# Windowed attention and gated linear attention with output projection and layer normalization

A Trainium2 kernel in Tile, and a series of changes to it. Each change is traced through the code, then its result is given.

The kernel walks 76 projection jobs, 38 for each half of 512 tokens; each job multiplies split weights (`wh`, `wl`) by split inputs (`xh`, `xl`) on TensorE and evacuates the PSUM accumulator into windowed attention, gated linear attention or gating code. Some steps that need several jobs' results are queued in `pending` and run by `run_later` one or more jobs afterwards, and gated outputs are stored to the DRAM tiles `yd`. Between jobs, sums of `w_out` blocks are formed in the DRAM tiles `td` by a plain DMA followed by an accumulating DMA. The output projection then uses seven block products instead of eight, with `y_part` and `w_part` supplying the operands and `collect` combining PSUM sums into `pre`, before `norm` applies the layer normalization. Tile tracks the accesses to every tile and generates the semaphore waits, while `order` adds scheduling edges only.

## The inputs

The reference program's inputs, by name, type and shape:

~~~text
x: float32 [1, 1024, 2048]
w_in: float32 [1, 2048, 5392]
w_gk_up: float32 [1, 16, 512]
b_gk: float32 [1, 512]
attn_sinks: float32 [1, 16]
gla_norm_w: float32 [1, 256]
w_out: float32 [1, 2048, 2048]
ln_g: float32 [1, 2048]
ln_b: float32 [1, 2048]
~~~

## The kernel

This version passes the check below.

~~~python
import numpy as np
from contextlib import ExitStack
import concourse.bass as bass
from concourse import mybir
from concourse._compat import with_exitstack
F32 = mybir.dt.float32
F32R = mybir.dt.float32r
I32 = mybir.dt.int32
AF = mybir.ActivationFunctionType
ALU = mybir.AluOpType
AX = mybir.AxisListType
PSUM = bass.MemoryType.PSUM
DRAM = bass.MemoryType.DRAM
P = 128
S = 1024
D = 2048
T = 512
NB = 4
KT = 16
HA = 16
NH = 4
RANK = 16
ALPHA = 2.0 ** 0.25
NEG = -1e30
LN_EPS = 1e-5
RMS_EPS = 1e-5
E_QA, E_KA, E_VA, E_ZA, E_QG, E_KG, E_ZG = 0, 8, 9, 10, 18, 22, 26
C_ID, C_MQ, C_MK, C_MC, C_LV = 0, 128, 256, 384, 512
LEVELS = [0, 1, 2, 4, 8, 16]
C_DUP = C_LV + 32 * len(LEVELS)
C_N = C_DUP + 1
ORDER = [
    "K V q0 k0 v0 a0 z0 a1 z1 g0 h0 a2 z2 q1 k1 v1 a3 z3 g1 h1 a4 z4 q2 k2 v2 a5 z5 g2 h2 a6 z6 q3 k3 v3 a7 z7 g3 h3",
    "K V q0 k0 v0 a0 z0 a1 z1 g0 h0 a2 z2 q1 k1 v1 a3 z3 g1 h1 a4 z4 q2 k2 v2 a5 z5 g2 h2 a6 z6 q3 k3 v3 a7 z7 g3 h3",
]
def constants():
    c = np.zeros((P, C_N), np.float32)
    i = np.arange(P)
    c[:, C_ID:C_ID + P] = np.eye(P)
    c[:, C_MQ:C_MQ + P] = i[None, :] > i[:, None]
    c[:, C_MK:C_MK + P] = i[:, None] > i[None, :]
    c[:, C_MC:C_MC + P] = i[:, None] <= i[None, :]
    j, q = (i % 32)[:, None], np.arange(32)[None, :]
    for n, h in enumerate(LEVELS):
        if h == 0:
            m = j == q
        else:
            m = (j // (2 * h) == q // (2 * h)) & (j % (2 * h) < h) & (q % (2 * h) >= h)
        c[:, C_LV + 32 * n:C_LV + 32 * n + 32] = m
    c[:, C_DUP] = -1.0 * (i % 32 >= RANK)
    return c
def rope_tables():
    half = 32
    inv = np.float32(1.0) / (np.float32(10000.0) ** (np.arange(half, dtype=np.float32) * np.float32(2.0) / np.float32(64)))
    ang = np.arange(S, dtype=np.float32)[None, :] * inv.astype(np.float32)[:, None]
    cos, sin = np.cos(ang).astype(np.float32), np.sin(ang).astype(np.float32)
    return np.tile(cos, (4, 1)), np.concatenate([-sin, sin, -sin, sin], 0)
@with_exitstack
def build(ctx: ExitStack, tc, xT, xr, w_e, w_v, w_gk, w_up, b_gk, cos_d, sin_d, cst_d, sinks, wn_d, w_out, g_d, b_d, out):
    nc = tc.nc
    V, A, G, PE, SP = nc.vector, nc.scalar, nc.gpsimd, nc.tensor, nc.sync
    raw_p = ctx.enter_context(tc.tile_pool(name="raw", bufs=4))
    w_p = ctx.enter_context(tc.tile_pool(name="wsp", bufs=8))
    x_p = ctx.enter_context(tc.tile_pool(name="xsp", bufs=16))
    dr_p = ctx.enter_context(tc.tile_pool(name="ydram", bufs=1, space=DRAM))
    mm = ctx.enter_context(tc.tile_pool(name="mm", bufs=3, space=PSUM))
    side = ExitStack()
    cp = side.enter_context(tc.tile_pool(name="cp", bufs=1))
    ap = side.enter_context(tc.tile_pool(name="ap", bufs=1))
    so = side.enter_context(tc.tile_pool(name="so", bufs=1, space=PSUM))
    sd = side.enter_context(tc.tile_pool(name="sd", bufs=3, space=PSUM))
    x0 = ExitStack()
    x0_p = x0.enter_context(tc.tile_pool(name="x0", bufs=8))
    def load(src, pool=None, pieces=1, ahead=2000):
        r = (pool or raw_p).tile([P, 2, 512], F32, name="raw", tag="raw")
        v = src.rearrange("p (u c) -> p u c", u=2)
        with tc.high_priority(ahead):
            for i in range(pieces):
                u = slice(2 * i // pieces, 2 * (i + 1) // pieces)
                ins = SP.dma_start(r[:, u], v[:, u])
                if ahead == 0:
                    tc.keep_in_program_order(ins)
        return [r[:, 0], r[:, 1]]
    def split(src, pool, tag):
        hi = pool.tile([P, 512], F32R, name=tag + "h", tag=tag + "h")
        lo = pool.tile([P, 512], F32R, name=tag + "l", tag=tag + "l")
        with tc.high_priority():
            A.copy(hi, src)
            V.tensor_tensor(lo, src, hi.bitcast(F32), ALU.subtract)
        return hi, lo
    def load_split(src, pool, tag, ahead=2000):
        out = []
        for i in range(src.shape[-1] // 1024):
            out += [split(u, pool, tag) for u in load(src[:, 1024 * i:1024 * i + 1024], ahead=ahead)]
        return out
    cst = cp.tile([P, C_N], F32, name="cst")
    ident = cst[:, C_ID:C_ID + P]
    wuph = cp.tile([P, 512], F32R, name="wuph")
    wupl = cp.tile([P, 512], F32R, name="wupl")
    bgk = cp.tile([P, NH], F32, name="bgk")
    sink = cp.tile([P, HA], F32, name="sink")
    wn = cp.tile([P, 2], F32, name="wn")
    nsink = cp.tile([P, HA], F32, name="nsink")
    wnh = cp.tile([P, 2], F32, name="wnh")
    neg = cp.tile([P, P], F32, name="neg")
    one = cp.tile([P, 1], F32, name="one")
    mhalf = cp.tile([P, 2], F32, name="mhalf")
    def load_consts():
        wup = x0_p.tile([P, 512], F32, name="wup", bufs=1)
        for t, src in ((cst, cst_d), (wup, w_up), (bgk, b_gk), (sink, sinks), (wn, wn_d)):
            tc.keep_in_program_order(SP.dma_start(t, src))
        V.tensor_scalar(nsink, sink, -1.0, None, ALU.mult)
        V.tensor_scalar(wnh, wn, 0.5, None, ALU.mult)
        A.copy(wuph, wup)
        V.tensor_tensor(wupl, wup, wuph.bitcast(F32), ALU.subtract)
        G.memset(neg, NEG)
        G.memset(one, 1.0)
        G.memset(mhalf, -0.5)
    kh = [cp.tile([P, 640], F32R, name=f"kh{g}") for g in range(2)]
    kl = [cp.tile([P, 640], F32R, name=f"kl{g}") for g in range(2)]
    vt = cp.tile([P, 5, P], F32, name="vt")
    st = [cp.tile([P, 256], F32, name=f"state{h}") for h in range(NH)]
    acc_a = cp.tile([P, NB, 32], F32, name="acc_a")
    G.memset(acc_a, 0.0)
    ah = cp.tile([P, NB, P], F32R, name="ah")
    G.tensor_copy(ah, acc_a.rearrange('p c i -> p (c i)').unsqueeze(1).to_broadcast([P, NB, P]))
    al = cp.tile([P, NB, P], F32R, name="al")
    G.tensor_copy(al, acc_a.rearrange('p c i -> p (c i)').unsqueeze(1).to_broadcast([P, NB, P]))
    td = {(i, f, q): dr_p.tile([P, 4 * T], F32, name=f"td{i}{f}{q}") for i in (4, 5, 6, 7) for f in range(2) for q in range(2)}
    ys_d = dr_p.tile([P, 8 * T], F32, name="ysum")
    yd = [[dr_p.tile([P, 4 * T], F32, name=f"yd{H}_{q}") for q in range(4)] for H in range(2)]
    job_head = [None]
    def main_f(ws, xs):
        accs = [mm.tile([P, T], F32, name="acc", tag="mm") for _ in ws]
        for k in range(KT):
            xh, xl = xs[k]
            c = slice((k % 4) * P, (k % 4) * P + P)
            for acc, w in zip(accs, ws):
                wh, wl = w[k // 4]
                first = PE.matmul(acc, wh[:, c], xh, start=(k == 0), stop=False)
                job_head[0] = first if k == 0 else job_head[0]
                PE.matmul(acc, wh[:, c], xl, start=False, stop=False)
                PE.matmul(acc, wl[:, c], xh, start=False, stop=(k == KT - 1))
        return accs
    def main_v(w, xs):
        acc = [mm.tile([P, 2, 256], F32, name="accv", tag="mm") for _ in range(2)]
        for k in range(KT):
            wh, wl = w[k // 2]
            c = slice((k % 2) * 256, (k % 2) * 256 + 256)
            xh, xl = xs[k]
            for tb in range(NB):
                o = acc[tb // 2][:, tb % 2]
                t = slice(tb * P, tb * P + P)
                first = PE.matmul(o, xh[:, t], wh[:, c], start=(k == 0 and tb % 2 == 0), stop=False, skip_group_check=True)
                job_head[0] = first if k == 0 else job_head[0]
                PE.matmul(o, xh[:, t], wl[:, c], start=False, stop=False, skip_group_check=True)
                PE.matmul(o, xl[:, t], wh[:, c], start=False, stop=(k == KT - 1), skip_group_check=True)
        return acc
    def silu2(acc, pool, tag, bufs):
        t = pool.tile([P, T], F32, name=tag, tag=tag, bufs=bufs)
        A.activation(t, acc, AF.Tanh, scale=0.5)
        V.scalar_tensor_tensor(t, t, 1.0, acc, ALU.add, ALU.mult)
        return t
    def rope(acc, tabs):
        cos, sin = tabs
        q = ap.tile([P, T], F32, name="rq", tag="rq")
        A.copy(q, acc)
        sw = ap.tile([P, T], F32, name="rs", tag="rs")
        for a in range(4):
            b = a ^ 1
            SP.dma_start(sw[32 * a:32 * a + 32], q[32 * b:32 * b + 32])
        V.tensor_tensor(q, q, cos, ALU.mult)
        G.tensor_tensor(sw, sw, sin, ALU.mult)
        V.tensor_tensor(q, q, sw, ALU.add)
        return q
    def keys(acc, tabs, H):
        r = rope(acc, tabs)
        for g in range(2):
            a, b = slice(64 * g, 64 * g + 64), slice(64 * (1 - g), 64 * (1 - g) + 64)
            if H:
                for t in (kh[g], kl[g]):
                    V.tensor_copy(t[:, 0:P], t[:, T:T + P].bitcast(F32))
            A.copy(kh[g][a, P:], r[a])
            A.copy(kh[g][b, P:], r[a])
            V.tensor_tensor(kl[g][a, P:], r[a], kh[g][a, P:].bitcast(F32), ALU.subtract)
            V.tensor_tensor(kl[g][b, P:], r[a], kh[g][a, P:].bitcast(F32), ALU.subtract)
    def values(acc, H):
        v = ap.tile([P, T], F32, name="va", tag="rq")
        A.copy(v, acc)
        if H:
            V.tensor_copy(vt[:, 0], vt[:, NB])
        pt = sd.tile([P, NB, P], F32, name="vtp", tag="sd")
        for n in range(NB):
            PE.transpose(pt[:, n], v[:, n * P:n * P + P], ident)
        A.copy(vt[:, 1:], pt)
    def attention(t, acc, tabs, H):
        g = t // 4
        r = rope(acc, tabs)
        qs = []
        for u in range(2):
            q = ap.tile([P, T], F32R, name=f"qs{u}", tag=f"qs{u}")
            a, b = slice(64 * u, 64 * u + 64), slice(64 * (1 - u), 64 * (1 - u) + 64)
            A.copy(q[a], r[a])
            V.tensor_tensor(q[b], r[a], q[a].bitcast(F32), ALU.subtract)
            qs.append(q)
        mq = cst[:, C_MQ:C_MQ + P].bitcast(I32)
        masks = cst[:, C_MK:C_MK + 2 * P].rearrange("p (h q) -> p h q", h=2).unsqueeze(1).to_broadcast([P, NB, 2, P])
        po = so.tile([P, T], F32, name="po", tag="po")
        pms = []
        for u in range(2):
            hd = 2 * t + u
            s = ap.tile([P, NB, P], F32, name="s", tag=f"s{u}")
            for pb in range(2):
                ps = sd.tile([P, 2, 256], F32, name="ps", tag="sd")
                for i in range(2):
                    n = 2 * pb + i
                    first = H == 0 and n == 0
                    o = ps[:, i, P:] if first else ps[:, i]
                    c = slice(n * P + (P if first else 0), n * P + 2 * P)
                    q = qs[u][:, n * P:n * P + P]
                    PE.matmul(o, q, kh[g][:, c], start=True, stop=False)
                    PE.matmul(o, q, kl[g][:, c], start=False, stop=True)
                d = s[:, 2 * pb:2 * pb + 2]
                A.copy(d, ps[:, :, P:])
                if H == 0 and pb == 0:
                    V.copy_predicated(d[:, 0], mq, neg)
                    V.copy_predicated(d[:, 1], mq, ps[:, 1, :P])
                else:
                    V.copy_predicated(d, mq.unsqueeze(1).to_broadcast([P, 2, P]), ps[:, :, :P])
            nm = ap.tile([P, NB], F32, name="nm", tag="nm", bufs=2)
            es = ap.tile([P, NB], F32, name="es", tag="es", bufs=2)
            sm = ap.tile([P, NB], F32, name="sm", tag="sm", bufs=2)
            V.tensor_reduce(nm, s, AX.X, ALU.max)
            V.tensor_scalar(nm, nm, -0.125, nsink[:, hd:hd + 1], ALU.mult, ALU.min)
            A.activation(es, nm, AF.Exp, bias=sink[:, hd:hd + 1])
            for n in range(NB):
                A.activation(s[:, n], s[:, n], AF.Exp, bias=nm[:, n:n + 1], scale=0.125, accum_out=sm[:, n:n + 1])
            V.tensor_tensor(sm, sm, es, ALU.add)
            V.reciprocal(sm, sm)
            G.tensor_tensor(s, s, sm.unsqueeze(2).to_broadcast([P, NB, P]), ALU.mult)
            pt = sd.tile([P, NB, P], F32, name="pt", tag="sd")
            for n in range(NB):
                PE.transpose(pt[:, n], s[:, n], ident)
            pm = ap.tile([P, NB, 2, P], F32, name="pm", tag=f"pm{u}")
            V.tensor_tensor(pm, pt.unsqueeze(2).to_broadcast([P, NB, 2, P]), masks, ALU.mult)
            pms.append(pm.rearrange("p n h q -> p (n h q)"))
        heads = []
        for j in range(-1 if H else 0, NB):
            for u in range(2):
                a, b = max(j * P, 0), min((j + 2) * P, T)
                a2, b2 = max((2 * j + 1) * P, 0), min((2 * j + 3) * P, 2 * T)
                x = PE.matmul(po[64 * u:64 * u + 64, a:b], vt[:, j + 1, 64 * g:64 * g + 64], pms[u][:, a2:b2], start=(len(heads) < 2), stop=(j == NB - 1), skip_group_check=True)
                if len(heads) < 2:
                    heads.append(x)
                else:
                    order(x, heads[u])
        return po
    def store_y(y, H, f):
        SP.dma_start(yd[H][f // 4][:, (f % 4) * T:(f % 4 + 1) * T], y)
    def attention_out(t, po, acc, H):
        sz = silu2(acc, ap, "sza", 1)
        V.scalar_tensor_tensor(sz, po, 0.5, sz, ALU.mult, ALU.mult)
        store_y(sz, H, t)
    def low_rank(acc, wgk, k, r):
        u = k % 4
        PE.matmul(acc[32 * u:32 * u + 32], wgk[:, 32 * k:32 * k + 32], r, start=(k < 4), stop=(k >= 12), tile_position=(0, 32 * u), skip_group_check=True)
    def diag(t, h, nb):
        return bass.AP(t.tensor, t.offset, [list(t.ap[0]), [2 * h, nb], [T + h, 2], [1, h]])
    def planes(t, h, nb):
        return bass.AP(t.tensor, t.offset, [list(t.ap[0]), [2 * h, nb], [h, 2], [1, h]])
    def totals(t, h, nb):
        return bass.AP(t.tensor, t.offset + T + 2 * h - 1, [list(t.ap[0]), [2 * h, nb], [-h, 2], [0, h]])
    def decays(hd, lr):
        dd = gp.tile([P, 2, T], F32, name="dd", tag="dd")
        G.memset(dd[:, 0], 0.0)
        ps = sd.tile([P, T], F32, name="gk", tag="sd")
        PE.matmul(ps, wuph[:, hd * P:hd * P + P], lr, start=True, stop=False)
        PE.matmul(ps, wupl[:, hd * P:hd * P + P], lr, start=False, stop=True)
        e = gp.tile([P, T], F32, name="ge", tag="w", bufs=4)
        A.activation(e, ps, AF.Abs, bias=bgk[:, hd:hd + 1])
        A.activation(e, e, AF.Exp, scale=-1.0)
        A.activation(e, e, AF.Ln, bias=one)
        V.tensor_scalar(dd[:, 1], ps, bgk[:, hd:hd + 1], 0.0, ALU.add, ALU.min)
        G.tensor_tensor(dd[:, 1], dd[:, 1], e, ALU.subtract)
        return dd
    def level_operand(kq, dd, h):
        nb = T // (2 * h)
        w = gp.tile([P, T], F32, name="w", tag="w", bufs=4)
        A.activation(planes(w, h, nb), diag(dd, h, nb), AF.Exp, scale=1.0 / 16.0)
        V.tensor_tensor(planes(w, h, nb), diag(kq, h, nb), planes(w, h, nb), ALU.mult)
        V.tensor_tensor(diag(dd, h, nb), diag(dd, h, nb), totals(dd, h, nb), ALU.add)
        return w
    def level_products(kq, w, h):
        left, right = (kq[:, 0], kq[:, 1]) if h == 0 else (w, w)
        m = max(h, 32)
        ps = sd.tile([P, NB, m], F32, name="pa", tag="sd")
        for c in range(NB):
            if h == 64:
                PE.matmul(ps[0:64, c], left[:, c * P:c * P + 64], right[:, c * P + 64:c * P + P], start=True, stop=True)
            elif h == 32:
                for u in range(2):
                    b = c * P + 64 * u
                    PE.matmul(ps[64 * u:64 * u + 32, c], left[:, b:b + 32], right[:, b + 32:b + 64], start=True, stop=True, tile_position=(0, 64 * u))
            else:
                for u in range(4):
                    b = slice(c * P + 32 * u, c * P + 32 * u + 32)
                    PE.matmul(ps[32 * u:32 * u + 32, c], left[:, b], right[:, b], start=True, stop=True, tile_position=(0, 32 * u))
        if h < 32:
            n = LEVELS.index(h)
            mk = cst[:, C_LV + 32 * n:C_LV + 32 * n + 32].bitcast(I32)
            V.copy_predicated(acc_a, mk.unsqueeze(1).to_broadcast([P, NB, 32]), ps)
            return
        for r in range(0, P, 2 * h):
            j, i = slice(r, r + h), slice(r + h, r + 2 * h)
            A.copy(ah[j, :, i], ps[j])
            V.tensor_tensor(al[j, :, i], ps[j], ah[j, :, i].bitcast(F32), ALU.subtract)
    NEAR, FAR = [1, 2, 4, 8], [16, 32, 64]
    def gla_near(kq, ws):
        for h in [0] + NEAR:
            level_products(kq, ws.get(h), h)
    def gla_far(kq, dd, ws):
        for h in FAR:
            level_products(kq, ws[h], h)
        for r in range(0, P, 32):
            b = slice(r, r + 32)
            G.tensor_copy(ah[b, :, b], acc_a[b])
            G.tensor_tensor(al[b, :, b], acc_a[b], ah[b, :, b].bitcast(F32), ALU.subtract)
        A.activation(dd, dd, AF.Exp, scale=1.0 / 16.0)
        V.tensor_tensor(kq, kq, dd, ALU.mult)
        qd = parts_of(kq[:, 1], "qd", [P, T], "w")
        pt = sd.tile([P, NB, P], F32, name="pk", tag="sd")
        for c in range(NB):
            PE.transpose(pt[:, c], kq[:, 0, c * P:c * P + P], ident)
        return parts_of(pt, "kd", [P, NB, P]), qd
    def parts_of(src, name, shape, tag=None):
        hi = gp.tile(shape, F32R, name=name + "h", tag=tag or name + "h", bufs=4 if tag else 1)
        lo = gp.tile(shape, F32R, name=name + "l", tag=tag or name + "l", bufs=4 if tag else 1)
        A.copy(hi, src)
        V.tensor_tensor(lo, src, hi.bitcast(F32), ALU.subtract)
        return hi, lo
    def product3(out, left, right, start, stop):
        (lh, ll), (rh, rl) = left, right
        return [PE.matmul(out, lh, rh, start=start, stop=False, skip_group_check=True),
                PE.matmul(out, lh, rl, start=False, stop=False, skip_group_check=True),
                PE.matmul(out, ll, rh, start=False, stop=stop, skip_group_check=True)]
    def gla_pairs(hd, v, dd, kd, qd, H):
        if H:
            sp = parts_of(st[hd], "sp", [P, 256])
        for pr in range(2):
            on = gp.tile([P, 2, 256], F32, name="on", tag="on", bufs=2)
            po = so.tile([P, 2, 256], F32, name="pg", tag="pg")
            ss = gp.tile([P, 2], F32, name="ss", tag="ss", bufs=2)
            for i in range(2):
                c = 2 * pr + i
                first, last = H == 0 and c == 0, H == 1 and c == NB - 1
                t = slice(c * P, c * P + P)
                vc = [x[:, c] for x in v]
                a = product3(po[:, i], (ah[:, c], al[:, c]), vc, i == 0, first)
                if i == 0:
                    head = a.pop(0)
                if not first:
                    a += product3(po[:, i], [x[:, t] for x in qd], sp, False, True)
                for x in a:
                    order(x, head)
                if not last:
                    pk = sd.tile([P, 256], F32, name="pkv", tag="sd")
                    product3(pk, [x[:, c] for x in kd], vc, True, True)
                    if first:
                        V.tensor_copy(st[hd], pk)
                    else:
                        V.scalar_tensor_tensor(st[hd], st[hd], dd[:, 1, c * P + P - 1:c * P + P], pk, ALU.mult, ALU.add)
                    if c < NB - 1:
                        sp = parts_of(st[hd], "sp", [P, 256])
                A.activation(on[:, i], po[:, i], AF.Square, accum_out=ss[:, i:i + 1])
            rs = rsqrt(gp, ss, 256.0, RMS_EPS, 2)
            for i in range(2):
                V.tensor_scalar(on[:, i], po[:, i], rs[:, i:i + 1], None, ALU.mult)
            yield pr, on
    def order(ins, head):
        with_dep = mybir.DependencyInfo(mybir.DependencyClass.NoSync, mybir.DependencyReason.DATA)
        tc.add_manual_dep(ins.ins, head.ins.name, with_dep, reason="after the bank's first")
        return ins
    def rsqrt(pool, ss, count, eps, n):
        v = pool.tile([P, n], F32, name="rv", tag="rv", bufs=2)
        r = pool.tile([P, n], F32, name="rr", tag="rr", bufs=2)
        q = pool.tile([P, n], F32, name="rt", tag="rt", bufs=2)
        V.tensor_scalar(v, ss, 1.0 / count, eps, ALU.mult, ALU.add)
        G.tensor_tensor(r, v, mh_of(n), ALU.pow)
        V.tensor_tensor(q, r, r, ALU.mult)
        V.tensor_tensor(q, q, v, ALU.mult)
        V.tensor_scalar(q, q, -0.5, 1.5, ALU.mult, ALU.add)
        V.tensor_tensor(r, r, q, ALU.mult)
        return r
    mh = [mhalf]
    def mh_of(n):
        return mh[0][:, :n]
    def gla_out(hd, gen, sz, H):
        for pr, on in gen:
            pt = sd.tile([P, 2, 2, P], F32, name="po", tag="sd")
            for u in range(2):
                for i in range(2):
                    PE.transpose(pt[:, u, i], on[:, i, u * P:u * P + P], ident)
            for u in range(2):
                c = slice(2 * pr * P, 2 * pr * P + 2 * P)
                z = sz[u][:, c].rearrange("p (i q) -> p i q", i=2)
                V.scalar_tensor_tensor(z, pt[:, u], wnh[:, u:u + 1], z, ALU.mult, ALU.mult)
        for u in range(2):
            store_y(sz[u], H, 8 + 2 * hd + u)
    class Job:
        def __init__(self, src, H, kind, evac=None, later=()):
            self.src, self.H, self.kind, self.evac, self.later = src, H, kind, evac, later
    jobs = []
    ctxs = [dict(), dict()]
    def e_job(H, e, evac=None, later=()):
        jobs.append(Job([w_e[e]], H, "f", evac, later))
    def half_jobs(H):
        c = ctxs[H]
        def qa(t):
            def evac(acc):
                c["acc", t] = acc
            def later():
                c["po", t] = attention(t, c.pop(("acc", t)), c["tabs"], H)
            e_job(H, E_QA + t, evac, (None, later))
        def za(t):
            e_job(H, E_ZA + t, lambda acc: attention_out(t, c.pop(("po", t)), acc, H))
        def q_job(hd):
            def evac(acc):
                c["kq", hd] = gp.tile([P, 2, T], F32, name="kq", tag="kq")
                A.mul(c["kq", hd][:, 1], acc, 128.0 ** -0.5)
            e_job(H, E_QG + hd, evac)
        def k_job(hd):
            def evac(acc):
                A.copy(c["kq", hd][:, 0], acc)
                c["dd", hd] = decays(hd, c["lr"])
                c["ws", hd] = {h: level_operand(c["kq", hd], c["dd", hd], h) for h in NEAR}
            e_job(H, E_KG + hd, evac)
        def v_job(hd):
            def evac(acc):
                v = c["v", hd] = [gp.tile([P, NB, 256], F32R, name=f"vg{i}", tag=f"vg{i}") for i in range(2)]
                for i in range(2):
                    o = slice(2 * i, 2 * i + 2)
                    A.copy(v[0][:, o], acc[i])
                    V.tensor_tensor(v[1][:, o], acc[i], v[0][:, o].bitcast(F32), ALU.subtract)
            def near():
                gla_near(c["kq", hd], c["ws", hd])
                c["ws", hd] = {h: level_operand(c["kq", hd], c["dd", hd], h) for h in FAR}
            def far():
                kd, qd = gla_far(c["kq", hd], c["dd", hd], c["ws", hd])
                c["pairs", hd] = gla_pairs(hd, c["v", hd], c["dd", hd], kd, qd, H)
            def pair():
                c.setdefault(("on", hd), []).append(next(c["pairs", hd]))
            jobs.append(Job([w_v[hd][:, :2048], w_v[hd][:, 2048:]], H, "v", evac, (near, far, pair, pair)))
        def zg(hd, u):
            def evac(acc):
                c["sz", hd, u] = silu2(acc, gp, f"szg{u}", 1)
            def later():
                gla_out(hd, c["on", hd], [c["sz", hd, 0], c["sz", hd, 1]], H)
            e_job(H, E_ZG + 2 * hd + u, evac, (None, later) if u else ())
        def ka():
            e_job(H, E_KA, lambda acc: keys(acc, c["tabs"], H))
        def va():
            e_job(H, E_VA, lambda acc: values(acc, H))
        make = {"K": ka, "V": va, "q": q_job, "k": k_job, "v": v_job, "g": lambda hd: zg(hd, 0), "h": lambda hd: zg(hd, 1), "a": qa, "z": za}
        for j in ORDER[H].split():
            make[j[0]](*map(int, j[1:]))
    def load_tabs(H):
        cos = ap.tile([P, T], F32, name="cos", tag="cos")
        sin = ap.tile([P, T], F32, name="sin", tag="sin")
        SP.dma_start(cos, cos_d[:, H * T:(H + 1) * T])
        SP.dma_start(sin, sin_d[:, H * T:(H + 1) * T])
        ctxs[H]["tabs"] = (cos, sin)
    def new_lr(H):
        ctxs[H]["x"] = []
        ctxs[H]["lracc"] = mm.tile([P, T], F32, name="lracc", tag="mm")
    def evac_lr(H):
        acc = ctxs[H].pop("lracc")
        lr = cp.tile([P, T], F32R, name="lr", tag="lr")
        A.copy(lr, acc)
        V.scalar_tensor_tensor(lr, lr.bitcast(F32), cst[:, C_DUP:C_DUP + 1], acc, ALU.mult, ALU.add)
        ctxs[H]["lr"] = lr
    half_jobs(0)
    n0 = len(jobs)
    half_jobs(1)
    n = len(jobs)
    paired = {0, n0 - 2, n0, n - 2}
    parts = {}
    def load_first(srcs):
        rs = [(p or raw_p).tile([P, 2, 512], F32, name="raw", tag="raw") for p in (x0_p, None, None)]
        for u in range(2):
            for r, src in zip(rs, srcs):
                tc.keep_in_program_order(SP.dma_start(r[:, u], src[:, 512 * u:512 * u + 512]))
        return [[r[:, 0], r[:, 1]] for r in rs]
    def begin(H, i):
        c = ctxs[H]
        new_lr(H)
        parts[i], parts[i + 1] = [], []
        xr = []
        if H:
            with tc.high_priority(2000):
                c["wgk"] = cp.tile([P, KT * 32], F32, name="wgk", tag="lr")
                SP.dma_start(c["wgk"], w_gk)
        for q in range(4):
            for j in range(2):
                src = xT[H, q][:, 1024 * j:1024 * j + 1024]
                if H:
                    xr += load(src)
                elif q or j:
                    xr += load(src, x0_p, 1, 0)
                if j == 0 and q % 2 == 0:
                    ws = [jobs[i + n].src[0][:, 512 * q:512 * q + 1024] for n in range(2)]
                    if H or q:
                        wr = [load(w, ahead=2000 * H) for w in ws]
                    else:
                        xr, *wr = load_first([src] + ws)
            for n in range(2):
                parts[i + n].append(split(wr[n][q % 2], w_p, "w"))
            for k in range(4 * q, 4 * q + 4):
                if H:
                    with tc.high_priority():
                        low_rank(c["lracc"], c["wgk"], k, xr[k])
                c["x"].append(split(xr[k], x_p, "x"))
            if H == 0 and q == 1:
                c["wgk"] = cp.tile([P, KT * 32], F32, name="wgk", tag="lr")
                tc.keep_in_program_order(SP.dma_start(c["wgk"], w_gk))
        if H == 0:
            parts[2] = load_split(jobs[2].src[0], w_p, "w", 0)
            load_consts()
        load_tabs(H)
        return xr
    sums = [(i, f, q) for i in (5, 7, 6, 4) for f in range(2) for q in range(2)]
    def sum_begin(i, f, q):
        eg, c = {5: (f, q), 7: (2 + f, q), 6: (2 + f, 2 + q), 4: (f, 2 + q)}[i]
        SP.dma_start(td[i, f, q], w_out[eg, c])
    def sum_end(i, f, q, behind):
        src = {5: w_out[2 + f, q], 7: w_out[2 + f, 2 + q], 6: td[5, f, q], 4: td[6, f, q]}[i]
        order(G.dma_start(td[i, f, q], src, accum_op=ALU.add, max_dma_last_dim=4096), behind)
    def get(i):
        if i not in parts:
            parts[i] = [w for src in jobs[i].src for w in load_split(src, w_p, "w")]
        return parts.pop(i)
    pending = []
    def run_later():
        due = [f for n, f in pending if n == 0]
        pending[:] = [(n - 1, f) for n, f in pending if n > 0]
        for f in due:
            f()
    i, started, ended = 0, 0, 0
    while i < n:
        H = jobs[i].H
        if i in (0, n0):
            xr0 = begin(H, i)
        group = [i, i + 1] if i in paired else [i]
        ws = [get(j) for j in group]
        if jobs[i].kind == "v":
            accs = [main_v(ws[0], ctxs[H]["x"])]
        else:
            accs = main_f(ws, ctxs[H]["x"])
        if i == 0:
            for k in range(KT):
                low_rank(ctxs[0]["lracc"], ctxs[0]["wgk"], k, xr0[k])
        if i in (0, n0):
            evac_lr(H)
        if i == 0:
            x0.close()
            gp = side.enter_context(tc.tile_pool(name="gp", bufs=1, reuse_waits="tile"))
        run_later()
        for j, acc in zip(group, accs):
            if jobs[j].evac:
                jobs[j].evac(acc)
            for at, f in enumerate(jobs[j].later):
                if f and at == 0:
                    f()
                elif f:
                    pending.append((at - 1, f))
        if i > 5 and i % 3 == 0 and started < len(sums):
            sum_begin(*sums[started])
            started += 1
        if i > 8 and i % 3 == 2 and ended < started:
            sum_end(*sums[ended], job_head[0])
            ended += 1
        i += len(group)
    while pending:
        run_later()
    side.close()
    op = ctx.enter_context(tc.tile_pool(name="op", bufs=5, space=PSUM, reuse_waits="tile"))
    lp = ctx.enter_context(tc.tile_pool(name="lp", bufs=1, reuse_waits="tile"))
    r_p = ctx.enter_context(tc.tile_pool(name="res", bufs=2, reuse_waits="tile"))
    pre = [lp.tile([P, D], F32, name=f"pre{tb}") for tb in range(2 * NB)]
    stats = [lp.tile([P, 4, 6], F32, name=f"stats{tb}") for tb in range(2 * NB)]
    gb = lp.tile([P, D], F32, name="gb")
    bb = lp.tile([P, D], F32, name="bb")
    eps = lp.tile([P, 1], F32, name="eps")
    G.memset(eps, LN_EPS)
    def y_raw(h, g, k, tag):
        r = x_p.tile([P, T], F32, name="yr", tag=tag)
        with tc.high_priority(2000):
            SP.dma_start(r, yd[h][2 * g + k // 4][:, (k % 4) * T:(k % 4 + 1) * T])
        return r
    def y_part(i, k):
        kept = ys_d[:, k * T:k * T + T]
        first, *more = {1: ((0, 0),), 2: ((0, 1),), 3: ((0, 1),), 4: ((1, 1),), 5: ((1, 0), (1, 1)),
                        6: ((1, 0), (1, 1), (0, 0)), 7: ((0, 0), (1, 0))}[i]
        a = y_raw(*first, k, "xh")
        if i == 3:
            b = x_p.tile([P, T], F32, name="yr", tag="xl")
            with tc.high_priority(2000):
                SP.dma_start(b, kept)
            G.tensor_tensor(a, a, b, ALU.add)
        for n, (h, g) in enumerate(more):
            b = y_raw(h, g, k, "xl" if n % 2 == 0 else "xh")
            G.tensor_tensor(a, a, b, ALU.subtract)
        if i == 6:
            A.dma_start(kept, a)
        return split(a, x_p, "x")
    def w_part(i, fp, q, pool, tag):
        r = raw_p.tile([P, 2, 512], F32, name="raw", tag="raw")
        with tc.high_priority(2000):
            if i in (1, 2, 3):
                eg, w = {1: (fp, 0), 2: (fp, 2), 3: (2 + fp, 2)}[i]
                src = w_out[eg, w + q // 2]
            else:
                src = td[i, fp, q // 2]
            SP.dma_start(r, src[:, (q % 2) * 1024:(q % 2) * 1024 + 1024].rearrange("p (u c) -> p u c", u=2))
        return [split(r[:, u], pool, tag) for u in range(2)]
    def product(acc, y, w, t, k, first, last):
        (yh, yl), (wh, wl) = y, w
        c = slice(t * P, t * P + P)
        PE.matmul(acc, yh[:, c], wh, start=(first and k == 0), stop=False, skip_group_check=True)
        PE.matmul(acc, yh[:, c], wl, start=False, stop=False, skip_group_check=True)
        PE.matmul(acc, yl[:, c], wh, start=False, stop=(last and k == 7), skip_group_check=True)
    def norm(tb, tail):
        z, r0 = pre[tb], tb * P
        mv = lp.tile([P, 2], F32, name="mv", tag="mv", bufs=2)
        V.bn_aggr(mv, stats[tb])
        v = lp.tile([P, 1], F32, name="rv", tag="rv", bufs=2)
        q = lp.tile([P, 1], F32, name="rt", tag="rt", bufs=2)
        rs = lp.tile([P, 1], F32, name="rr", tag="rr", bufs=2)
        with tc.high_priority():
            A.activation(q, mv[:, 1:2], AF.Sqrt, bias=eps)
        V.tensor_scalar(v, mv[:, 1:2], -0.5, -0.5 * LN_EPS, ALU.mult, ALU.add)
        V.scalar_tensor_tensor(z, z, mv[:, 0:1], gb, ALU.subtract, ALU.mult)
        V.reciprocal(rs, q)
        V.scalar_tensor_tensor(q, rs, v, rs, ALU.mult, ALU.mult)
        V.scalar_tensor_tensor(rs, q, 1.5, rs, ALU.add, ALU.mult)
        n = 4 if tail else 1
        for u in range(n):
            c = slice(D // n * u, D // n * (u + 1))
            V.scalar_tensor_tensor(z[:, c], z[:, c], rs, bb[:, c], ALU.mult, ALU.add)
            if tb < NB:
                SP.dma_start(out[r0:r0 + P, c], z[:, c])
        if tb >= NB:
            late.append(lambda: tc.keep_in_program_order(SP.dma_start(out[r0:r0 + P, :], z)))
    late = []
    def stat(tb, eg):
        V.bn_stats(stats[tb][:, eg], pre[tb][:, eg * 512:eg * 512 + 512])
    def residual(tb):
        r = r_p.tile([P, 1024], F32, name="res", tag="res")
        SP.dma_start(r, xr[tb * P:tb * P + P, 1024:])
        V.scalar_tensor_tensor(pre[tb][:, 1024:], r, ALPHA, pre[tb][:, 1024:], ALU.mult, ALU.add)
    FIRST, LAST = (1, 5), (4, 3)
    def collect(i, fp, t, acc):
        lo, hi = slice(fp * 512, fp * 512 + 512), slice(1024 + fp * 512, 1024 + fp * 512 + 512)
        c11, c12, c21, c22 = pre[t][:, lo], pre[t][:, hi], pre[NB + t][:, lo], pre[NB + t][:, hi]
        if i == 1:
            V.scalar_tensor_tensor(c11, c11, ALPHA, acc, ALU.mult, ALU.add)
        elif i == 6:
            A.mul(c12, acc, -1.0)
        elif i == 7:
            A.mul(c22, acc, -1.0)
        elif i == 4:
            V.scalar_tensor_tensor(c21, c21, ALPHA, acc, ALU.mult, ALU.add)
            stat(NB + t, fp)
        elif i == 5:
            V.tensor_tensor(c22, c22, acc, ALU.add)
            stat(NB + t, 2 + fp)
        elif i == 3:
            V.tensor_tensor(c12, c12, acc, ALU.add)
            stat(t, 2 + fp)
        else:
            V.tensor_tensor(c11, c11, acc, ALU.add)
            stat(t, fp)
    accs = {}
    count = 0
    def banks(n):
        nonlocal count
        out = []
        for _ in range(n):
            pool, tag = (mm, "mm") if count % 8 < 3 else (op, "op")
            out.append(pool.tile([P, 512], F32, name="acco", tag=tag))
            count += 1
        return out
    seq = (1, 6, 7, 4, 5, 3, 2)
    ys = {(seq[0], k): y_part(seq[0], k) for k in range(2)}
    for n, i in enumerate(seq[:-1]):
        if i in (1, 4):
            for t in range(NB):
                tb = t + (NB if i == 4 else 0)
                SP.dma_start(pre[tb][:, :1024], xr[tb * P:tb * P + P, :1024])
        if i == 7:
            SP.dma_start(gb, g_d)
            SP.dma_start(bb, b_d)
        if i in (7, 4):
            for t in range(NB):
                residual(t + (NB if i == 4 else 0))
        for fp in range(2):
            if i in FIRST:
                accs[fp] = banks(NB)
            for k in range(8):
                if k % 2 == 0:
                    ws = w_part(i, fp, k // 2, w_p, "w")
                    for k2 in (k, k + 1):
                        if fp == 1:
                            ys[seq[n + 1], k2] = y_part(seq[n + 1], k2)
                        elif (i, k2) not in ys:
                            ys[i, k2] = y_part(i, k2)
                for t in range(NB):
                    product(accs[fp][t], ys[i, k], ws[k % 2], t, k, i in FIRST, i in LAST)
                if i == 3 and fp == 0 and k % 2:
                    norm(NB + k // 2, False)
            for t in range(NB):
                collect(i, fp, t, accs[fp][t])
    ws = []
    for q in range(4):
        ws += list(zip(w_part(2, 0, q, w_p, "w"), w_part(2, 1, q, x_p, "x")))
    for f in late:
        f()
    for ts in ((0, 1), (2,), (3,)):
        acc = {(t, fp): a for t in ts for fp, a in zip(range(2), banks(2))}
        whole = len(ts) == 1
        if not whole:
            for k in range(8):
                for t, fp in acc:
                    product(acc[t, fp], ys[2, k], ws[k][fp], t, k, True, True)
        for t in ts:
            for fp in range(2):
                if whole:
                    for k in range(8):
                        product(acc[t, fp], ys[2, k], ws[k][fp], t, k, True, True)
                collect(2, fp, t, acc[t, fp])
            norm(t, t == NB - 1)
def layouts(x, w_in, w_gk_up, b_gk, attn_sinks, gla_norm_w, w_out, ln_g, ln_b):
    f = lambda a: np.ascontiguousarray(np.asarray(a, np.float32))
    x, w = np.asarray(x)[0], np.asarray(w_in)[0]
    a = {}
    a["xT"] = f(x.reshape(2, T, 4, 4, P).transpose(0, 2, 4, 3, 1).reshape(2, 4, P, 4 * T))
    a["xr"] = f(x)
    cols = np.concatenate([w[:, :3328], w[:, 4352:5376]], 1)
    a["w_e"] = f(cols.reshape(KT, P, 34, P).transpose(2, 1, 0, 3).reshape(34, P, KT * P))
    a["w_v"] = f(w[:, 3328:4352].reshape(KT, P, NH, 256).transpose(2, 1, 0, 3).reshape(NH, P, KT * 256))
    gk = np.zeros((P, KT, 32), np.float32)
    gk[:, :, :RANK] = gk[:, :, RANK:] = w[:, 5376:].reshape(KT, P, RANK).transpose(1, 0, 2)
    a["w_gk"] = f(gk.reshape(P, KT * 32))
    up = np.zeros((4, 32, 512), np.float32)
    up[:, :RANK] = up[:, RANK:] = np.asarray(w_gk_up)[0]
    a["w_up"] = f(up.reshape(P, 512))
    a["b_gk"] = f(np.asarray(b_gk)[0].reshape(NH, P).T)
    a["cos"], a["sin"] = (f(t) for t in rope_tables())
    a["cst"] = constants()
    a["sinks"] = f(np.broadcast_to(np.asarray(attn_sinks)[0], (P, HA)))
    a["wn"] = f(np.asarray(gla_norm_w)[0].reshape(2, P).T)
    a["w_out"] = f(np.asarray(w_out)[0].reshape(4, 4, P, 4, 512).transpose(3, 0, 2, 1, 4).reshape(4, 4, P, 2048))
    a["g"] = f(np.broadcast_to(np.asarray(ln_g)[0], (P, D)))
    a["b"] = f(np.broadcast_to(np.asarray(ln_b)[0], (P, D)))
    return a
def kernel(**inputs):
    import concourse.bacc as bacc
    import concourse.tile as tile
    from concourse.bass_utils import run_bass_kernel_spmd
    nc = bacc.Bacc("TRN2", target_bir_lowering=False, num_devices=1)
    arrays, args = {}, []
    for name, a in layouts(**inputs).items():
        arrays[f"in_{name}_dram"] = a
        args.append(nc.dram_tensor(f"in_{name}_dram", a.shape, mybir.dt.from_np(a.dtype), kind="ExternalInput").ap())
    out = nc.dram_tensor("out_0_dram", (S, D), F32, kind="ExternalOutput").ap()
    with tile.TileContext(nc, schedule_with_timeline_sim=True) as tc:
        build(tc, *args, out)
    r = run_bass_kernel_spmd(nc, [arrays], core_ids=[0])
    return np.asarray(r.results[0]["out_0_dram"]).reshape(1, S, D)
~~~

## The check

Each version is built for the chip and then run in the instruction-level simulator with its race detector on. The run must end, and the outputs must be finite and agree with the reference within bounds. A version can fail by a data race (a PSUM bank conflict among them), a semaphore race, a deadlock, NaN or inf, wrong values, a read of memory that it has not written, or a refusal by the build. The simulator fills memory that was never written with NaN and refuses most reads of bytes that still belong to an earlier tile. Tile gives a tile its slot at its first write; tiles of one tag take their slots in the order in which the code first writes them, while other ready work may be reordered; a deadlock over slots is found when the kernel is built.

## Change 1, to the kernel above

~~~diff
--- before.py
+++ after.py
@@ -137,8 +137,7 @@
             c = slice((k % 4) * P, (k % 4) * P + P)
             for acc, w in zip(accs, ws):
                 wh, wl = w[k // 4]
-                first = PE.matmul(acc, wh[:, c], xh, start=(k == 0), stop=False)
-                job_head[0] = first if k == 0 else job_head[0]
+                PE.matmul(acc, wh[:, c], xh, start=(k == 0), stop=False)
                 PE.matmul(acc, wh[:, c], xl, start=False, stop=False)
                 PE.matmul(acc, wl[:, c], xh, start=False, stop=(k == KT - 1))
         return accs
~~~

`main_f` no longer records its first matmul in `job_head[0]`, so only `main_v` now sets the instruction that `sum_end` passes to `order`. Two things are to be checked: whether `job_head[0]` holds a matmul when `sum_end` first runs, and whether each accumulating DMA into `td` is ordered against the other accesses of its bytes whichever matmul `order` names.

`ORDER[0]` lists `v0` fifth, so job 4 has kind "v". At `k == 0` `main_v` stores its four `first` matmuls in `job_head[0]` one after another, and the one for `tb` 3 stays. `sum_end` needs `i > 8 and i % 3 == 2`, so its first call is at `i` 11. Nothing sets the entry back to `None`. Each of the 16 calls, at `i` 11 to 56, names a matmul already emitted, and the edge closes no circle.

Each `td` entry is a DRAM tile. `sum_begin` writes it, `sum_end` accumulates into it, and `w_part` reads it. For (6, 0, 0) the write comes at `i` 30 and the accumulate at 35, reading `td[5, 0, 0]`, accumulated at 11. Tile puts semaphore waits between these accesses. The Trainium skill's page "DMA: Bandwidth & Descriptors" asks for exactly such a wait beside an accumulating DMA. The `NoSync` edge of `order` carries no wait, so which matmul it names does not touch this ordering.

Verdict: it passes the check.

Result: the version passed the check.

## Change 2, to the kernel above

~~~diff
--- before.py
+++ after.py
@@ -151,8 +151,7 @@
             for tb in range(NB):
                 o = acc[tb // 2][:, tb % 2]
                 t = slice(tb * P, tb * P + P)
-                first = PE.matmul(o, xh[:, t], wh[:, c], start=(k == 0 and tb % 2 == 0), stop=False, skip_group_check=True)
-                job_head[0] = first if k == 0 else job_head[0]
+                PE.matmul(o, xh[:, t], wh[:, c], start=(k == 0 and tb % 2 == 0), stop=False, skip_group_check=True)
                 PE.matmul(o, xh[:, t], wl[:, c], start=False, stop=False, skip_group_check=True)
                 PE.matmul(o, xl[:, t], wh[:, c], start=False, stop=(k == KT - 1), skip_group_check=True)
         return acc
~~~

`main_v` no longer records its first matmul in `job_head[0]`, so only `main_f` now sets the instruction that `sum_end` passes to `order`. Two things are to be checked: whether the accesses of `td` stay ordered when `order` names an earlier job's matmul, and whether `job_head[0]` holds an instruction at every call of `sum_end`.

The 16 calls of `sum_end` fall at `i` 11, 14 and so on to 56. The v jobs are 4, 15, 24, 33, 42, 53, 62 and 71, so only `i` 53 is both. There `job_head[0]` names the matmul of job 52, `k1`. That call is the fifteenth, for (4, 1, 0): it adds `td[6, 1, 0]` into `td[4, 1, 0]`. `sum_begin` wrote the destination at `i` 51, and the source was accumulated at 41. All three are DMAs on tracked DRAM tiles, so Tile makes the accumulate wait on both earlier completions. The edge from `order` is `NoSync`; naming an earlier matmul only loosens the schedule and removes no wait.

`job_head` starts as `[None]`. Iteration 0 is a pair of kind "f", so `main_f` runs with two accumulators and stores a matmul for each at `k == 0`. The entry therefore holds an instruction from `i` 0 on. `main_v` leaves it alone, and the first `sum_end` comes at 11.

Verdict: it passes the check.

Result: the version passed the check.

## Change 3, to the kernel above

~~~diff
--- before.py
+++ after.py
@@ -605,10 +605,11 @@
             b = x_p.tile([P, T], F32, name="yr", tag="xl")
             with tc.high_priority(2000):
                 SP.dma_start(b, kept)
-            G.tensor_tensor(a, a, b, ALU.add)
-        for n, (h, g) in enumerate(more):
+            G.tensor_tensor(a, a, b, ALU.subtract)
+        more = {5: ((1, 1, 1),), 6: ((1, 1, 1), (0, 0, -1)), 7: ((1, 0, -1),)}
+        for n, (h, g, sign) in enumerate(more.get(i, ())):
             b = y_raw(h, g, k, "xl" if n % 2 == 0 else "xh")
-            G.tensor_tensor(a, a, b, ALU.subtract)
+            G.tensor_tensor(a, a, b, ALU.add if sign > 0 else ALU.subtract)
         if i == 6:
             A.dma_start(kept, a)
         return split(a, x_p, "x")
~~~

`y_part` now subtracts `kept` for product 3 and builds the operands of products 5, 6 and 7 from a table of signed blocks. Two things are to be checked: whether the signed operands of products 5, 6 and 7 match the weight sums in `td` and the signs in `collect`, and whether `ys_d` as stored by product 6 has the sign product 3 needs.

Call the `y` blocks (0, 0), (0, 1), (1, 0), (1, 1) A11, A12, A21, A22, and the `w_out` blocks B likewise. `td[5]` holds B11+B12, `td[7]` B12+B22, `td[6]` B11+B12+B22, and `td[4]` that plus B21. The new table makes operand 5 A21+A22, operand 6 A21+A22-A11 and operand 7 A11-A21. Products 1, 6, 7 and 4 share one accumulation, which `collect` adds into `c21`. A11 cancels and A21 keeps B11. A22, however, gathers B11+B12+B22 from product 6 and B11+B12+B21+B22 from product 4, so `c21` carries an extra 2·A22·(B11+B12+B22).

`ys_d` receives A21+A22-A11, and product 3 subtracts it. With `A.mul(c12, acc, -1.0)`, `c12` becomes -(P1+P6)+P5+P3, which is A11·B12+A12·B22 plus 2·(A11-A21-A22)·B22. `c22` ends with -A22·B22 where it needs +A22·B22. Only `c11` is right. `norm` then normalizes wrong sums in the other three blocks, `c21` being rows from 512 on and columns below 1024.

Verdict: it gives wrong values.

Result: the version gave wrong values.

~~~text
output 0 (1, 1024, 2048): relative error 1.118e+00 (under 2e-2 is asked for); farthest at (0, 774, 928): 12.829134941101074 for -7.144797325134277
~~~

## Change 4, on top of change 2

~~~diff
--- before.py
+++ after.py
@@ -126,10 +126,9 @@
     G.tensor_copy(ah, acc_a.rearrange('p c i -> p (c i)').unsqueeze(1).to_broadcast([P, NB, P]))
     al = cp.tile([P, NB, P], F32R, name="al")
     G.tensor_copy(al, acc_a.rearrange('p c i -> p (c i)').unsqueeze(1).to_broadcast([P, NB, P]))
-    td = {(i, f, q): dr_p.tile([P, 4 * T], F32, name=f"td{i}{f}{q}") for i in (4, 5, 6, 7) for f in range(2) for q in range(2)}
+    td = [dr_p.tile([P, 16, 4, 256], F32, name=f"td{f}") for f in range(2)]
     ys_d = dr_p.tile([P, 8 * T], F32, name="ysum")
     yd = [[dr_p.tile([P, 4 * T], F32, name=f"yd{H}_{q}") for q in range(4)] for H in range(2)]
-    job_head = [None]
     def main_f(ws, xs):
         accs = [mm.tile([P, T], F32, name="acc", tag="mm") for _ in ws]
         for k in range(KT):
@@ -137,8 +136,7 @@
             c = slice((k % 4) * P, (k % 4) * P + P)
             for acc, w in zip(accs, ws):
                 wh, wl = w[k // 4]
-                first = PE.matmul(acc, wh[:, c], xh, start=(k == 0), stop=False)
-                job_head[0] = first if k == 0 else job_head[0]
+                PE.matmul(acc, wh[:, c], xh, start=(k == 0), stop=False)
                 PE.matmul(acc, wh[:, c], xl, start=False, stop=False)
                 PE.matmul(acc, wl[:, c], xh, start=False, stop=(k == KT - 1))
         return accs
@@ -526,13 +524,18 @@
             load_consts()
         load_tabs(H)
         return xr
-    sums = [(i, f, q) for i in (5, 7, 6, 4) for f in range(2) for q in range(2)]
-    def sum_begin(i, f, q):
-        eg, c = {5: (f, q), 7: (2 + f, q), 6: (2 + f, 2 + q), 4: (f, 2 + q)}[i]
-        SP.dma_start(td[i, f, q], w_out[eg, c])
-    def sum_end(i, f, q, behind):
-        src = {5: w_out[2 + f, q], 7: w_out[2 + f, 2 + q], 6: td[5, f, q], 4: td[6, f, q]}[i]
-        order(G.dma_start(td[i, f, q], src, accum_op=ALU.add, max_dma_last_dim=4096), behind)
+    def weight_sums(n):
+        f, k, u = n // 16, n % 16 // 2, n % 2
+        c = slice((k % 4) * 512 + u * 256, (k % 4) * 512 + u * 256 + 256)
+        r = raw_p.tile([P, 4, 256], F32, name="raw", tag="raw")
+        b11, b12, b21, b22 = r[:, 0], r[:, 1], r[:, 2], r[:, 3]
+        for t, (eg, q) in ((b11, (f, 0)), (b12, (2 + f, 0)), (b21, (f, 2)), (b22, (2 + f, 2))):
+            SP.dma_start(t, w_out[eg, q + k // 4][:, c])
+        G.tensor_tensor(b11, b12, b11, ALU.subtract)
+        G.tensor_tensor(b12, b22, b12, ALU.subtract)
+        G.tensor_tensor(b22, b22, b11, ALU.subtract)
+        G.tensor_tensor(b21, b21, b22, ALU.subtract)
+        SP.dma_start(td[f][:, n % 16], r)
     def get(i):
         if i not in parts:
             parts[i] = [w for src in jobs[i].src for w in load_split(src, w_p, "w")]
@@ -543,7 +546,7 @@
         pending[:] = [(n - 1, f) for n, f in pending if n > 0]
         for f in due:
             f()
-    i, started, ended = 0, 0, 0
+    i = 0
     while i < n:
         H = jobs[i].H
         if i in (0, n0):
@@ -571,12 +574,8 @@
                     f()
                 elif f:
                     pending.append((at - 1, f))
-        if i > 5 and i % 3 == 0 and started < len(sums):
-            sum_begin(*sums[started])
-            started += 1
-        if i > 8 and i % 3 == 2 and ended < started:
-            sum_end(*sums[ended], job_head[0])
-            ended += 1
+        if i > 5 and i % 2 == 0 and i // 2 - 3 < 32:
+            weight_sums(i // 2 - 3)
         i += len(group)
     while pending:
         run_later()
@@ -596,18 +595,18 @@
             SP.dma_start(r, yd[h][2 * g + k // 4][:, (k % 4) * T:(k % 4 + 1) * T])
         return r
     def y_part(i, k):
+        at = {1: "00", 2: "01", 3: "01", 4: "11", 5: "10", 6: "10", 7: "00"}[i]
+        a = y_raw(int(at[0]), int(at[1]), k, "xh")
         kept = ys_d[:, k * T:k * T + T]
-        first, *more = {1: ((0, 0),), 2: ((0, 1),), 3: ((0, 1),), 4: ((1, 1),), 5: ((1, 0), (1, 1)),
-                        6: ((1, 0), (1, 1), (0, 0)), 7: ((0, 0), (1, 0))}[i]
-        a = y_raw(*first, k, "xh")
         if i == 3:
             b = x_p.tile([P, T], F32, name="yr", tag="xl")
             with tc.high_priority(2000):
                 SP.dma_start(b, kept)
-            G.tensor_tensor(a, a, b, ALU.add)
-        for n, (h, g) in enumerate(more):
+            G.tensor_tensor(a, a, b, ALU.subtract)
+        more = {5: ((1, 1, 1),), 6: ((1, 1, 1), (0, 0, -1)), 7: ((1, 0, -1),)}
+        for n, (h, g, sign) in enumerate(more.get(i, ())):
             b = y_raw(h, g, k, "xl" if n % 2 == 0 else "xh")
-            G.tensor_tensor(a, a, b, ALU.subtract)
+            G.tensor_tensor(a, a, b, ALU.add if sign > 0 else ALU.subtract)
         if i == 6:
             A.dma_start(kept, a)
         return split(a, x_p, "x")
@@ -616,10 +615,11 @@
         with tc.high_priority(2000):
             if i in (1, 2, 3):
                 eg, w = {1: (fp, 0), 2: (fp, 2), 3: (2 + fp, 2)}[i]
-                src = w_out[eg, w + q // 2]
+                src = w_out[eg, w + q // 2][:, (q % 2) * 1024:(q % 2) * 1024 + 1024]
+                SP.dma_start(r, src.rearrange("p (u c) -> p u c", u=2))
             else:
-                src = td[i, fp, q // 2]
-            SP.dma_start(r, src[:, (q % 2) * 1024:(q % 2) * 1024 + 1024].rearrange("p (u c) -> p u c", u=2))
+                j = {5: 0, 7: 1, 4: 2, 6: 3}[i]
+                SP.dma_start(r.rearrange("p u (h c) -> p (u h) c", h=2), td[fp][:, 4 * q:4 * q + 4, j])
         return [split(r[:, u], pool, tag) for u in range(2)]
     def product(acc, y, w, t, k, first, last):
         (yh, yl), (wh, wl) = y, w
@@ -663,9 +663,9 @@
         if i == 1:
             V.scalar_tensor_tensor(c11, c11, ALPHA, acc, ALU.mult, ALU.add)
         elif i == 6:
-            A.mul(c12, acc, -1.0)
+            A.copy(c12, acc)
         elif i == 7:
-            A.mul(c22, acc, -1.0)
+            A.copy(c22, acc)
         elif i == 4:
             V.scalar_tensor_tensor(c21, c21, ALPHA, acc, ALU.mult, ALU.add)
             stat(NB + t, fp)
~~~

The accumulating DMAs into `td` give way to `weight_sums`, which forms four weight combinations on GpSimd in a `raw` tile, and `y_part` and `collect` change signs to match. Two things are to be checked: whether the in-place differences, `y_part` and `collect` together give the original product, and whether all chunks of `td` are written in the layout `w_part` reads.

Call the `y` blocks A and the `w_out` blocks B. The four subtractions leave B12-B11 in slot 0 of `r`, B22-B12 in slot 1, B22-B12+B11 in slot 3 and B21-B22+B12-B11 in slot 2. `w_part` gives slots 0, 1, 2, 3 to products 5, 7, 4, 6, whose operands are A21+A22, A11-A21, A22 and A21+A22-A11. P1+P6+P7+P4 reduces to A21·B11+A22·B21 for `c21`. P1+P6+P7, copied unnegated, plus P5 gives A21·B12+A22·B22 for `c22`. P1+P6+P5+P3, with A12 minus `kept` on B22, gives A11·B12+A12·B22 for `c12`.

`weight_sums(i // 2 - 3)` runs at every even `i` from 6 to 68. The pairs at 36 and 38 start on even numbers, so `n` takes all of 0 to 31, 16 chunks for each `f`. Chunk `n % 16` is 2k+u. `w_part` reads chunks 4q to 4q+3, both halves of k 2q and 2q+1, and `(u h)` lays them out as two rows of 512. Tile makes this read wait for the stores.

Verdict: it passes the check.

Result: the version passed the check.

## Change 5, on top of change 4

~~~diff
--- before.py
+++ after.py
@@ -106,9 +106,9 @@
     one = cp.tile([P, 1], F32, name="one")
     mhalf = cp.tile([P, 2], F32, name="mhalf")
     def load_consts():
-        wup = x0_p.tile([P, 512], F32, name="wup", bufs=1)
+        wup = raw_p.tile([P, 2, 512], F32, name="raw", tag="raw")[:, 0]
         for t, src in ((cst, cst_d), (wup, w_up), (bgk, b_gk), (sink, sinks), (wn, wn_d)):
-            tc.keep_in_program_order(SP.dma_start(t, src))
+            SP.dma_start(t, src)
         V.tensor_scalar(nsink, sink, -1.0, None, ALU.mult)
         V.tensor_scalar(wnh, wn, 0.5, None, ALU.mult)
         A.copy(wuph, wup)
@@ -128,6 +128,7 @@
     G.tensor_copy(al, acc_a.rearrange('p c i -> p (c i)').unsqueeze(1).to_broadcast([P, NB, P]))
     td = [dr_p.tile([P, 16, 4, 256], F32, name=f"td{f}") for f in range(2)]
     ys_d = dr_p.tile([P, 8 * T], F32, name="ysum")
+    vd = [[dr_p.tile([P, NB, 512], F32, name=f"vd{H}_{F}") for F in range(2)] for H in range(2)]
     yd = [[dr_p.tile([P, 4 * T], F32, name=f"yd{H}_{q}") for q in range(4)] for H in range(2)]
     def main_f(ws, xs):
         accs = [mm.tile([P, T], F32, name="acc", tag="mm") for _ in ws]
~~~

`load_consts` takes `wup` from the `raw` tag of `raw_p` and drops `keep_in_program_order` from the constant loads; an unused DRAM tile list `vd` is added. Two things are to be checked: whether `wup` can obtain its `raw` slot without waiting on work queued behind its own load, and whether every reader of the constants still waits for their loads.

In `raw_p`, with 4 slots, `load_first` takes two tiles, the loads at `q` 2 take two, `parts[2]` takes two, and `wup` is the seventh. It needs three releases. Tiles 1 to 4 are released by eight `split` calls, which fill the 8 "wh" and 8 "wl" slots of `w_p`, all free at the start. The splits of tiles 5 and 6 do wait for `main_f` to free "wh" slots, but `wup` needs none of their releases. Tiles 1 to 4 precede `wup` in the tag's write order, and their splits read no constant, so nothing behind the load of `wup` has to run first.

`load_consts` is called in `begin`, in code before every reader, among them `evac_lr` with `cst`, `values` with `ident`, `decays` with `bgk` and `wuph`, `attention` with `sink`. The five loads write five different tiles. Tile makes each reader wait for its own load, and `keep_in_program_order` fixed only where the DMA was issued. `vd` is never written and takes no slot.

Verdict: it passes the check.

Result: the version passed the check.

## Change 6, on top of change 4

~~~diff
--- before.py
+++ after.py
@@ -446,7 +446,7 @@
                 c["pairs", hd] = gla_pairs(hd, c["v", hd], c["dd", hd], kd, qd, H)
             def pair():
                 c.setdefault(("on", hd), []).append(next(c["pairs", hd]))
-            jobs.append(Job([w_v[hd][:, :2048], w_v[hd][:, 2048:]], H, "v", evac, (near, far, pair, pair)))
+            e_job(H, E_KG + hd, evac, (None, near, far, pair, pair))
         def zg(hd, u):
             def evac(acc):
                 c["sz", hd, u] = silu2(acc, gp, f"szg{u}", 1)
~~~

`v_job` now queues an `e_job` on `w_e[E_KG + hd]` in place of the "v" job on `w_v[hd]`, and its later steps start one job later. Two things are to be checked: whether `evac` receives accumulators that hold the values in the shape its `acc[i]` copies need, and whether `near`, `far` and both `pair` calls run before `gla_out` needs their results.

`e_job` makes a job of kind "f", so the loop calls `main_f` with one weight, and `accs` holds one `[P, T]` tile. `main_v` returns a list of two `[P, 2, 256]` tiles, and `evac` is written for that list. With a single tile, `acc[0]` indexes the partition dimension and leaves only the 512 columns, while `v[0][:, o]` is `[128, 2, 256]`. The Trainium skill's page "SBUF — State Buffer" takes an operand's partitions from dim 0, and here these are 512 against 128. `A.copy(v[0][:, o], acc[i])` cannot be built, and tracing stops at job 4, `v0`.

The later steps keep their order: `near`, `far` and both `pair` calls fall in `run_later` at 5 to 8, and `gla_out` of `h0` at 11. For `hd` 3 of the first half the second `pair` and `gla_out` share `i` 38, with `pair` queued first. A second fault is that `w_e[E_KG + hd]` holds key columns, so `v` would hold keys. That shows only in computed values, and the build stops before any exist.

Verdict: the build refuses it.

Result: the version was refused by the build.

~~~text
AssertionError: tensor_copy partition size mismatch: AP[0] has 128 partitions, AP[1] has 512 partitions
  line 775, in kernel: build(tc, *args, out)
  line 571, in build: jobs[j].evac(acc)
  line 439, in evac: A.copy(v[0][:, o], acc[i])
~~~
